# Rework of the mLSTM and pooling phase: accumulate-DMA weight splits, adaLN modulation columns spread over earlier phases, and a new order of work per head

A Trainium2 kernel in Tile, reviewed for correctness before it was run.

## The reference

~~~python
import math
import jax, jax.numpy as jnp
from jax import lax
import numpy as np
D_MODEL = 1024
BATCH = 1
SEQ = 512
DEPTH = 1
GRID_W = 64
CTX_LEN = 256
POOL_GROUPS = 4
POOL_WINDOWS = (2, 4, 8, 16)
POOL_WIDTH = D_MODEL
POOL_GROUP_DIM = POOL_WIDTH // POOL_GROUPS
M_HEADS = 4
M_HEAD_DIM = D_MODEL // M_HEADS
M_WIDTH = M_HEADS * M_HEAD_DIM
CONV_W = 3
CHUNK = 128
D_FF = -(-8 * D_MODEL // (3 * 256)) * 256
N_GATE_COLS = 4 * M_HEADS
IN_COLS = POOL_WIDTH + 4 * M_WIDTH + 2 * D_MODEL + N_GATE_COLS
EPS = 1e-6
kernel_name = "hybrid_pool_mlstm_dit_prefix"
def _rmsnorm(x, gain):
    xf = x.astype(jnp.float32)
    y = xf * lax.rsqrt(jnp.mean(xf * xf, axis=-1, keepdims=True) + EPS)
    return y.astype(x.dtype) * gain
def _modulate(x, gain, shift, scale):
    return _rmsnorm(x, gain) * (1 + scale) + shift
def _swiglu(h, w_in, w_out):
    g, u = jnp.split(h @ w_in, 2, axis=-1)
    return (jax.nn.silu(g) * u) @ w_out
def _window_sum(x, w, axis):
    n = x.shape[axis]
    cs = jnp.cumsum(x, axis=axis)
    zero = jnp.zeros_like(lax.slice_in_dim(cs, 0, 1, axis=axis))
    cs = jnp.concatenate([zero, cs], axis=axis)
    t = jnp.arange(n)
    lo = jnp.clip(t - w // 2, 0, n)
    hi = jnp.clip(t + w // 2, 0, n)
    s = jnp.take(cs, hi, axis=axis) - jnp.take(cs, lo, axis=axis)
    return s, (hi - lo).astype(x.dtype)
def _pool_mixer(u, w_pool, scale, on_grid):
    B, N, _ = u.shape
    G = POOL_GROUP_DIM
    uf = u.astype(jnp.float32)
    outs = []
    for g, w in enumerate(POOL_WINDOWS):
        ug = uf[..., g * G:(g + 1) * G]
        if on_grid:
            rows = N // GRID_W
            ug2 = ug.reshape(B, rows, GRID_W, G)
            s_r, cnt_r = _window_sum(ug2, w, 1)
            s_rc, cnt_c = _window_sum(s_r, w, 2)
            mean = (s_rc / (cnt_r[:, None] * cnt_c[None, :])[None, :, :, None]).reshape(B, N, G)
        else:
            s, cnt = _window_sum(ug, w, 1)
            mean = s / cnt[None, :, None]
        outs.append(jnp.einsum('bnc,cd->bnd', (mean - ug).astype(u.dtype), w_pool[g]))
    return jnp.concatenate(outs, axis=-1) * scale
def _short_conv(x, w, b):
    n = x.shape[1]
    pad = CONV_W // 2
    xp = jnp.pad(x, ((0, 0), (pad, pad), (0, 0)))
    y = b
    for j in range(CONV_W):
        y = y + xp[:, j:j + n] * w[j]
    return y
def _to_heads(a):
    B, N, _ = a.shape
    return a.reshape(B, N, M_HEADS, M_HEAD_DIM).transpose(0, 2, 1, 3).astype(jnp.float32)
def _flip_t(a):
    return jnp.flip(a, axis=2)
def _mlstm_prepare(q, k, v, gates_pre, conv_w, conv_b, b_gates):
    qk = jax.nn.silu(_short_conv(jnp.concatenate([q, k], axis=-1), conv_w, conv_b))
    q, k = jnp.split(qk, 2, axis=-1)
    g = (gates_pre + b_gates).astype(jnp.float32).transpose(0, 2, 1)
    i_f, f_f, i_b, f_b = jnp.split(g, 4, axis=1)
    return _to_heads(q) * M_HEAD_DIM ** -0.5, _to_heads(k), _to_heads(v), (i_f, f_f, i_b, f_b)
def _mlstm_scan(q, k, v, i_pre, f_pre, state):
    B, H, N, dk = q.shape
    dv = v.shape[-1]
    L = CHUNK
    nc = N // L
    logf = jax.nn.log_sigmoid(f_pre)
    def to_chunks(a):
        return jnp.moveaxis(a.reshape(B, H, nc, L, *a.shape[3:]), 2, 0)
    mask = jnp.tril(jnp.ones((L, L), dtype=bool))
    def step(carry, inp):
        C0, n0, m0 = carry
        qc, kc, vc, ic, fc = inp
        b = jnp.cumsum(fc, axis=-1)
        a = b + m0[..., None]
        Dm = jnp.where(mask, b[..., :, None] - b[..., None, :] + ic[..., None, :], -jnp.inf)
        m = jnp.maximum(a, jnp.max(Dm, axis=-1))
        S = jnp.einsum('bhtd,bhsd->bhts', qc, kc) * jnp.exp(Dm - m[..., None])
        sa = jnp.exp(a - m)
        num = jnp.einsum('bhts,bhsv->bhtv', S, vc) + sa[..., None] * jnp.einsum('bhtd,bhdv->bhtv', qc, C0)
        den = jnp.sum(S, axis=-1) + sa * jnp.einsum('bhtd,bhd->bht', qc, n0)
        h = num / jnp.maximum(jnp.abs(den), jnp.exp(-m))[..., None]
        bL = b[..., -1]
        w = bL[..., None] - b + ic
        m_new = jnp.maximum(bL + m0, jnp.max(w, axis=-1))
        ws = jnp.exp(w - m_new[..., None])
        s0 = jnp.exp(bL + m0 - m_new)
        C_new = s0[..., None, None] * C0 + jnp.einsum('bhsd,bhsv->bhdv', kc * ws[..., None], vc)
        n_new = s0[..., None] * n0 + jnp.einsum('bhs,bhsd->bhd', ws, kc)
        return (C_new, n_new, m_new), h
    state, hs = lax.scan(step, state, (to_chunks(q), to_chunks(k), to_chunks(v), to_chunks(i_pre), to_chunks(logf)))
    h = jnp.moveaxis(hs, 0, 2).reshape(B, H, N, dv)
    return h, state
def _mlstm_bidir(q, k, v, gates, state_f, state_b):
    i_f, f_f, i_b, f_b = gates
    h_f, st_f = _mlstm_scan(q, k, v, i_f, f_f, state_f)
    h_b, st_b = _mlstm_scan(_flip_t(q), _flip_t(k), _flip_t(v), _flip_t(i_b), _flip_t(f_b), state_b)
    return h_f + _flip_t(h_b), st_f, st_b
def _mlstm_readout(h, o, gain):
    B, H, N, dh = h.shape
    h = h.transpose(0, 2, 1, 3)
    h = h * lax.rsqrt(jnp.mean(h * h, axis=-1, keepdims=True) + EPS)
    h = h.reshape(B, N, H * dh).astype(o.dtype) * gain
    return h * jax.nn.sigmoid(o)
def _token_mixer(a_lat, a_ctx, w_in, b_gates, conv_w, conv_b, w_pool, pool_scale, mh_gain, w_out, with_ctx_out):
    split_at = np.cumsum([POOL_WIDTH, M_WIDTH, M_WIDTH, M_WIDTH, M_WIDTH, D_MODEL, D_MODEL]).tolist()
    p_lat = jnp.split(a_lat @ w_in, split_at, axis=-1)
    p_ctx = jnp.split(a_ctx @ w_in, split_at, axis=-1)
    qc, kc, vc, gc = _mlstm_prepare(p_ctx[1], p_ctx[2], p_ctx[3], p_ctx[7], conv_w, conv_b, b_gates)
    ql, kl, vl, gl = _mlstm_prepare(p_lat[1], p_lat[2], p_lat[3], p_lat[7], conv_w, conv_b, b_gates)
    B = a_ctx.shape[0]
    state0 = (jnp.zeros((B, M_HEADS, M_HEAD_DIM, M_HEAD_DIM), jnp.float32),
              jnp.zeros((B, M_HEADS, M_HEAD_DIM), jnp.float32),
              jnp.zeros((B, M_HEADS), jnp.float32))
    h_ctx, st_f, st_b = _mlstm_bidir(qc, kc, vc, gc, state0, state0)
    h_lat, _, _ = _mlstm_bidir(ql, kl, vl, gl, st_f, st_b)
    def merge(p, h, on_grid):
        pool_out = _pool_mixer(p[0], w_pool, pool_scale, on_grid)
        m_out = _mlstm_readout(h, p[4], mh_gain)
        y = jax.nn.sigmoid(p[5]) * pool_out + jax.nn.sigmoid(p[6]) * m_out
        return y @ w_out
    mix_lat = merge(p_lat, h_lat, True)
    mix_ctx = merge(p_ctx, h_ctx, False) if with_ctx_out else None
    return mix_lat, mix_ctx
def setup_inputs(seed: int = 0) -> dict:
    key = jax.random.key(seed)
    ks = jax.random.split(key, 24)
    def nrm(k, shape, scale):
        return jax.random.normal(k, shape, jnp.float32) * scale
    G = POOL_GROUP_DIM
    gi = nrm(ks[11], (DEPTH, 2, M_HEADS), 0.1)
    gf = jnp.linspace(3.0, 6.0, M_HEADS, dtype=jnp.float32) + nrm(ks[12], (DEPTH, 2, M_HEADS), 0.1)
    b_gates = jnp.stack([gi, gf], axis=2).reshape(DEPTH, N_GATE_COLS)
    return {
        "x": nrm(ks[0], (BATCH, SEQ, D_MODEL), 1.0),
        "c": nrm(ks[1], (BATCH, D_MODEL), 1.0),
        "ctx": nrm(ks[2], (BATCH, CTX_LEN, D_MODEL), 1.0),
        "c_ctx": nrm(ks[3], (D_MODEL,), 1.0),
        "norm_mix": 1.0 + nrm(ks[4], (DEPTH, D_MODEL), 0.02),
        "norm_ffn": 1.0 + nrm(ks[5], (DEPTH, D_MODEL), 0.02),
        "norm_final": 1.0 + nrm(ks[6], (D_MODEL,), 0.02),
        "w_ada": nrm(ks[7], (DEPTH, D_MODEL, 6 * D_MODEL), 0.5 * D_MODEL ** -0.5),
        "b_ada": nrm(ks[8], (DEPTH, 6 * D_MODEL), 0.01),
        "w_in": nrm(ks[9], (DEPTH, D_MODEL, IN_COLS), D_MODEL ** -0.5),
        "b_gates": b_gates,
        "conv_w": nrm(ks[13], (DEPTH, CONV_W, 2 * M_WIDTH), CONV_W ** -0.5),
        "conv_b": nrm(ks[14], (DEPTH, 2 * M_WIDTH), 0.01),
        "w_pool": nrm(ks[15], (DEPTH, POOL_GROUPS, G, G), G ** -0.5),
        "pool_scale": 1.0 + nrm(ks[16], (DEPTH, POOL_WIDTH), 0.1),
        "mh_gain": 1.0 + nrm(ks[17], (DEPTH, M_WIDTH), 0.02),
        "w_out": nrm(ks[18], (DEPTH, D_MODEL, D_MODEL), D_MODEL ** -0.5),
        "w_ffn_in": nrm(ks[19], (DEPTH, D_MODEL, 2 * D_FF), D_MODEL ** -0.5),
        "w_ffn_out": nrm(ks[20], (DEPTH, D_FF, D_MODEL), D_FF ** -0.5),
    }
def reference(x, c, ctx, c_ctx, norm_mix, norm_ffn, norm_final, w_ada, b_ada, w_in, b_gates, conv_w, conv_b,
              w_pool, pool_scale, mh_gain, w_out, w_ffn_in, w_ffn_out):
    xc = ctx
    for l in range(DEPTH):
        last = l == DEPTH - 1
        mod = jax.nn.silu(c) @ w_ada[l] + b_ada[l]
        mod_c = jax.nn.silu(c_ctx) @ w_ada[l] + b_ada[l]
        sh1, sc1, g1, sh2, sc2, g2 = jnp.split(mod[:, None, :], 6, axis=-1)
        csh1, csc1, cg1, csh2, csc2, cg2 = jnp.split(mod_c, 6)
        a_lat = _modulate(x, norm_mix[l], sh1, sc1)
        a_ctx = _modulate(xc, norm_mix[l], csh1, csc1)
        mix_lat, mix_ctx = _token_mixer(a_lat, a_ctx, w_in[l], b_gates[l], conv_w[l], conv_b[l], w_pool[l],
                                        pool_scale[l], mh_gain[l], w_out[l], not last)
        x = x + g1 * mix_lat
        x = x + g2 * _swiglu(_modulate(x, norm_ffn[l], sh2, sc2), w_ffn_in[l], w_ffn_out[l])
        if not last:
            xc = xc + cg1 * mix_ctx
            xc = xc + cg2 * _swiglu(_modulate(xc, norm_ffn[l], csh2, csc2), w_ffn_in[l], w_ffn_out[l])
    return _rmsnorm(x, norm_final)
_drawn_inputs = setup_inputs
def setup_inputs(seed=0):
    import zlib
    import numpy as np
    out = dict(_drawn_inputs(seed))
    spreads = {}
    factors = {'ctx': 4.666,
     'norm_mix': 8.0,
     'norm_ffn': 8.0,
     'norm_final': 7.788,
     'b_ada': 5.3,
     'conv_w': 12.936,
     'conv_b': 64.0,
     'pool_scale': 3.336,
     'mh_gain': 64.0,
     'c_ctx': 4.465}
    for name, (base, spread) in spreads.items():
        noise = np.random.default_rng([zlib.crc32(name.encode()), seed]).standard_normal(out[name].shape)
        drawn = base * np.exp(spread * noise) if base else spread * noise
        out[name] = __import__('jax').numpy.asarray(drawn.astype(out[name].dtype))
    for name, factor in factors.items():
        out[name] = (out[name] * factor).astype(out[name].dtype)
    return out
~~~

## The kernel before

This version passed the check below.

Parts that the change does not touch are left out, as marked.

~~~python
import itertools
import math
from contextlib import ExitStack
import numpy as np
import concourse.bass as bass
import concourse.tile as tile
from concourse import mybir
from concourse._compat import with_exitstack
F32 = mybir.dt.float32
F32R = mybir.dt.float32r
AF = mybir.ActivationFunctionType
ALU = mybir.AluOpType
PSUM = bass.MemoryType.PSUM
DRAM = bass.MemoryType.DRAM
P = 128
D = 1024
KT = D // P
T = 512
TC = 256
NTOK = (T + TC) // P
H = 4
DH = 256
DFF = 2816
FT = DFF // P
EPS = 1e-6
NEG = -1.0e30
NG = 16
BUFS = {"a": 24, "tmp": 7, "kq": 7, "q": 4, "E": 6, "Sp": 10, "m": 7, "pm": 4, "act": 16, "x1": 8, "oh": 5, "ol": 5}
LINE = 256
NEXT = 48
WMAX = KT // 2 * (DH + NG)
PBW = 15 * 71
FIRST = (24, 40, 25, 41, 26, 42)
C_NM, C_NF, C_NFIN = 0, 8, 16
C_CW, C_CB = 24, 72
C_PS, C_MG, C_C, C_CC, C_BA = 88, 96, 104, 112, 120
NPAR = 168
U0, Q0, K0, O0, G5, G6 = 0, 8, 16, 24, 32, 40
WARM = (32, 2, 2, 2, 5)
NOSYNC = mybir.DependencyInfo(mybir.DependencyClass.NoSync, mybir.DependencyReason.DATA)
@with_exitstack
def layer_kernel(ctx: ExitStack, tc, xT, cT, w0, w1, wv0, wv, wada_a, wada_b, par, crow, bg, wpool,
                 wout, wffi, wffo, icnt, consts, out):
    nc = tc.nc
    V = nc.vector
    cnt = [0]
    pools, homes, stacks = {}, {}, {}
    def open_pool(name, tags, side="left"):
        st = ExitStack()
        p = st.enter_context(tc.tile_pool(name=name, bufs=1, side=side, reuse_waits="tile"))
# ... lines 51 to 56 left out
    def tl(tag, shape, dtype=F32, bufs=1, align=None):
        cnt[0] += 1
        return homes[tag].tile(shape, dtype, name=f"{tag}_{cnt[0]}", tag=tag, bufs=bufs, align_bytes=align)
    def S(tag, dtype=F32):
        return tl(tag, [P, T], dtype, BUFS[tag], LINE)
    ps = ctx.enter_context(tc.tile_pool(name="ps", bufs=4, space=PSUM))
    dram = ctx.enter_context(tc.tile_pool(name="dram", bufs=1, space=DRAM))
    def PS(tag="ps"):
        cnt[0] += 1
        return ps.tile([P, 512], F32, name=f"{tag}{cnt[0]}", tag=tag, bufs=4)
    open_pool("main", ("wr", "wh", "wl", "tmp", "small", "rc", "rc2"))
    open_pool("ap", ("a",), "right")
    open_pool("xs", ("x",), "right")
    open_pool("vg", ("vh", "vl", "gate"))
    open_pool("hgp", ("hg",))
    open_pool("st", ("cx", "ada", "rs"))
    def small(shape, nm, dtype=F32, home="small"):
        return homes[home].tile(shape, dtype, name=nm, tag=nm, bufs=1)
    def tanh_half(out_, in_):
        nc.scalar.activation(out_, in_, AF.Tanh, scale=0.5)
    def gated(out_, t, x):
        V.scalar_tensor_tensor(out_, t, 1.0, x, ALU.add, ALU.mult)
    parm = small([P, NPAR], "parm")
    nc.sync.dma_start(parm, par)
    def pcol(base, j):
        return parm[:, base + j:base + j + 1]
    mhalf = small([P, 8], "mhalf")
    V.memset(mhalf, -0.5)
    sil = small([P, KT, 32], "sil")
    V.memset(sil, 0.0)
    warm = small([P, P], "warm", home="x")
    V.memset(warm, 0.0)
    sg, hc = small([P, 16], "sg"), small([P, 16], "hc")
    V.tensor_scalar(hc, parm[:, C_C:C_C + 16], 0.5, None, ALU.mult)
    tanh_half(sg, parm[:, C_C:C_C + 16])
    for j in range(2):
        gated(sil[:, :, j], sg[:, j * 8:(j + 1) * 8], hc[:, j * 8:(j + 1) * 8])
    bsc1 = small([P, KT], "bsc1")
    V.tensor_scalar(bsc1, parm[:, C_BA + 8:C_BA + 16], 1.0, None, ALU.add)
    bnf1 = small([P, KT], "bnf1")
    V.tensor_scalar(bnf1, parm[:, C_BA + 32:C_BA + 40], 1.0, None, ALU.add)
    half_ps = small([P, KT], "half_ps")
    V.tensor_scalar(half_ps, parm[:, C_PS:C_PS + KT], -0.5, None, ALU.mult)
    quarter_mg = small([P, KT], "quarter_mg")
    V.tensor_scalar(quarter_mg, parm[:, C_MG:C_MG + KT], 0.25, None, ALU.mult)
    x_sb, x_sb2 = [], []
    for k in range(0, KT, 2):
# ... lines 104 to 106 left out
        x_sb += [xx[:, :T], xx[:, T:]]
    ones = small([P, P], "ones")
    nc.gpsimd.memset(ones, 1.0)
    ident = small([P, P], "ident")
    nc.sync.dma_start(ident, consts[:, :P])
    wbank = PS("pat")
    def keep_warm(n, zero):
        for i in range(n):
            nc.tensor.matmul(wbank[:, :zero.shape[-1]], zero, zero, start=True, stop=True)
    keep_warm(WARM[0], warm)
    def wide(tag, bufs=2):
        return tl(tag, [P, D], F32R, bufs, LINE)
    def wload(src, n, dst=None, skip=0):
        raw = tl("wr", [P, WMAX], F32, 3)
        nc.sync.dma_start(raw[:, :n], src)
        if dst is None:
            wh, wl = (tl(t, [P, WMAX], F32R, 2, LINE)[:, skip:skip + n] for t in ("wh", "wl"))
            nc.scalar.copy(wh, raw[:, :n])
            V.tensor_sub(wl, raw[:, :n], wh.bitcast(F32))
            return [(wh[:, i * P:(i + 1) * P], wl[:, i * P:(i + 1) * P]) for i in range(n // P)], wh, wl
        if dst == "wide":
            h, l = (wide(t)[:, skip:skip + n] for t in ("gh", "gl"))
            split(raw[:, :n], h, l)
            return [(h[:, i * P:(i + 1) * P], l[:, i * P:(i + 1) * P]) for i in range(n // P)], None, None
        if isinstance(dst, str):
            dst = (dst, dst)
        parts = []
        for c in range(0, n, T):
            m = min(T, n - c)
            h, l = (S(t, F32R) for t in dst)
            nc.scalar.copy(h[:, :m], raw[:, c:c + m])
            V.tensor_sub(l[:, :m], raw[:, c:c + m], h[:, :m].bitcast(F32))
            parts += [(h[:, i * P:(i + 1) * P], l[:, i * P:(i + 1) * P]) for i in range(m // P)]
        return parts, None, None
    def split(src, h, l):
        nc.scalar.copy(h, src)
        V.tensor_sub(l, src, h.bitcast(F32))
        return h, l
    def tsplit(src, tag):
        return split(src, S(tag, F32R), S(tag, F32R))
    def mm3(dst, wparts, aparts, first=True, last=True, on=False):
        n = len(wparts)
        for i, ((wh, wl), (ah, al)) in enumerate(zip(wparts, aparts)):
            nc.tensor.matmul(dst, wh, ah, start=first and i == 0, stop=False, skip_group_check=on)
            nc.tensor.matmul(dst, wh, al, start=False, stop=False, skip_group_check=on)
            nc.tensor.matmul(dst, wl, ah, start=False, stop=last and i == n - 1, skip_group_check=on)
    def vload(src, n, i):
        _, wh, wl = wload(src[:, i * 4 * n:(i + 1) * 4 * n], 4 * n, skip=min(NEXT, WMAX - 4 * n))
        return [(wh[:, c * n:(c + 1) * n], wl[:, c * n:(c + 1) * n]) for c in range(4)]
    def kt(q, k):
        return tuple(t[:, k * TC:(k + 1) * TC] for t in q)
    def quarter(q):
        return [kt(q, k) for k in range(4)]
    def ptiles(h, l, o=0):
        return [(h[:, o + i * P:o + (i + 1) * P], l[:, o + i * P:o + (i + 1) * P]) for i in range(4)]
    banks = []
    class Seven:
        def __init__(self, src, ops):
            self.src, self.ops = src, ops
        def prepare(self, j):
            src = self.src(j)
            a = tl("wr", [P, WMAX], F32, 3)[:, :D]
            b = tl("ur", [P, D], F32, 2)
            nc.sync.dma_start(b, src[1])
            nc.sync.dma_start(a, src[0])
            a11, a12, a21, a22 = a[:, :T], a[:, T:], b[:, :T], b[:, T:]
            p = {}
            def direct(nm, w, dram=None):
                h, l = S("oh", F32R), S("ol", F32R)
                nc.scalar.copy(h, w)
                if dram is None:
                    V.tensor_sub(l, w, h.bitcast(F32))
                else:
                    nc.scalar.activation(l, w, AF.Copy, scale=-1.0)
                    nc.gpsimd.dma_start(l, dram, accum_op=ALU.add)
                p[nm] = ptiles(h, l)
            def summed(names, o, h, l):
# ... lines 184 to 193 left out
            yield
            direct("A12", a12, src[0][:, T:])
            yield
            V.tensor_add(s3, a11, a21)
            V.tensor_add(s4, s2, a12)
            yield
            summed(("S3", "S4"), D, *(tl(t, [P, WMAX], F32R, 2, LINE)[:, :D] for t in ("wh", "wl")))
            yield
            direct("A22", a22, src[1][:, T:])
            yield p
        def prepared(self, j):
# ... lines 205 to 207 left out
        def front(self, j, p):
# ... lines 209 to 212 left out
            yield
            mm3(w, p["S1"], ops["N1"])
            q = S("tmp")
            nc.scalar.copy(q[:, :TC], w)
            yield
            mm3(x, p["S2"], ops["N2"], first=False, on=True)
            V.tensor_add(y, x, q[:, :TC])
            yield
            mm3(z, p["A12"], ops["B21"], first=False, on=True)
            s = S("tmp")
            self.first(s, z)
            yield p, x, y, q, s
        def back(self, j, p, x, y, q, s):
            self.begin(j)
            mm3(x, p["S3"], self.ops["T3"], first=False, on=True)
            V.tensor_add(q[:, TC:], x, q[:, :TC])
            yield
            mm3(y, p["S4"], self.ops["B22"], first=False, on=True)
            self.later(j, s, y, q)
            yield
            mm3(x, p["A22"], self.ops["T4"], first=False, on=True)
            self.done(j, s, x, q)
            yield
        def run(self, lo, hi, p=None):
            prev = None
            early = p is not None
            p = p or self.prepared(lo)
            for j in range(lo, hi + 1):
                f = self.front(j, p) if j < hi else None
                if early:
                    next(f)
# ... lines 244 to 247 left out
                if f and not early:
                    next(f)
                    next(f)
                early = False
                next(b, None)
                if f:
# ... lines 254 to 258 left out
    class SumSq:
        q = None
        def __init__(self, urgent=()):
            self.urgent = urgent
            self.n = {}
            self.last = {}
        def add(self, src, c):
            n = self.n[c.start] = self.n.get(c.start, 0) + 1
            if self.q is None:
                self.q = S("tmp")
            if n == 1:
                nc.scalar.activation(self.q[:, c], src, AF.Square)
                return
            sq = S("tmp")
            nc.scalar.activation(sq[:, c], src, AF.Square)
            if n == KT and c.start in self.urgent:
                self.last[c.start] = sq
# ... lines 276 to 301 left out
    ALL = slice(0, T)
    HALF = (slice(0, T // 2), slice(T // 2, T))
# ... lines 304 to 321 left out
    def mod_cols(k, rows):
# ... lines 323 to 329 left out
        V.tensor_scalar(sm[:, k, :], both[:, 1, :], bsc1[:, k:k + 1], pcol(C_NM, k), ALU.add, ALU.mult)
    def modulate(src, r, scale, shift, h, l, between=None):
        t1 = S("tmp")
        t1 = t1[:, :src.shape[-1]]
# ... lines 334 to 418 left out
    for k in range(KT):
# ... lines 420 to 427 left out
        if k < 4:
            nc.sync.dma_start(cxt[k], cT[:, k * 512:(k + 1) * 512])
            for e in range(2):
                stc.add(c_sb[2 * k + e], slice(0, TC))
        if k == 4:
            sd = stc.rstd_cols(slice(0, TC))
        if k == 5:
            nc.scalar.copy(rs_c[:, :TC], stc.rstd_rows(sd, slice(0, TC)))
        if k == KT - 2:
            wv_first = vload(wv0, DH + NG, 0)
        if k in (5, 6):
            ctx_quad(4 * (k - 5))
# ... lines 440 to 444 left out
    manual.__exit__(None, None, None)
    wv_first += vload(wv0, DH + NG, 1)
    acc0 = dict(zip(FIRST, acc0))
    close_pool("st")
    open_pool("g2", ("sg", "ur", "oh", "ol"))
    def conv_part(acc, n, j, dsts=None):
        y = S("tmp")
        nc.scalar.activation(y[:, :n], acc[:, :n], AF.Identity, bias=pcol(C_CB, j), scale=pcol(C_CW, 16 + j))
        V.scalar_tensor_tensor(y[:, 1:n], acc[:, 0:n - 1], pcol(C_CW, j), y[:, 1:n], ALU.mult, ALU.add)
        V.scalar_tensor_tensor(y[:, 0:n - 1], acc[:, 1:n], pcol(C_CW, 32 + j), y[:, 0:n - 1], ALU.mult, ALU.add)
        s = S("tmp")
        tanh_half(s[:, :n], y[:, :n])
        gated(y[:, :n], s[:, :n], y[:, :n])
        return split(y[:, :n], *dsts) if dsts else tsplit(y, "kq")
    def lat_tile(idx):
        if idx in acc0:
            return acc0[idx]
        acc = PS()
        mm3(acc, wload(w1[idx], D)[0], aT)
        return acc
    def crow_setup():
        t = tl("pb", [P, PBW], F32, 2)
        nc.sync.dma_start(crow_s, crow.broadcast_to([P, D]))
        tanh_half(t[:, :D], crow_s)
        gated(crow_s, t[:, :D], crow_s)
    def queries(h):
        return [conv_part(lat_tile(Q0 + 2 * h + dk), T, 2 * h + dk,
                          [tl("q", [P, T + NEXT], F32R, BUFS["q"], LINE)[:, NEXT:] for _ in range(2)]) for dk in range(2)]
    def keys(h):
        ks = []
        kch, kcl = S("kq", F32R), S("kq", F32R)
        for dk in range(2):
            w = wload(w1[K0 + 2 * h + dk], D, None if h else "Sp")[0]
            acc, acc2 = PS(), PS()
            mm3(acc[:, :TC], w, acT)
            mm3(acc2, w, aT)
            o = dk * TC
            ch, cl = conv_part(acc, TC, KT + 2 * h + dk, (kch[:, o:o + TC], kcl[:, o:o + TC]))
            lh, ll = conv_part(acc2, T, KT + 2 * h + dk)
            ks.append([(a[:, i * P:(i + 1) * P], b[:, i * P:(i + 1) * P])
                       for a, b, m in ((ch, cl, 2), (lh, ll, 4)) for i in range(m)])
        return ks
    def pooled(j):
        w = (2, 4, 8, 16)[j // 2]
        R, W0 = 8, 64
        lw, rw = w // 2, w // 2 - 1
        wid = W0 + lw + rw
        rl, rr = (lw, rw) if w <= 8 else (0, 0)
        def view(t, r, c):
            return t[:, :r * c].rearrange("p (r c) -> p r c", r=r)
        def pb(r, c):
            return view(tl("pb", [P, PBW], F32, 2), r, c)
        n = R + rl + rr
        A = view(tl("pa", [P, PBW]), n, wid)
        nc.gpsimd.memset(A, 0.0)
        nc.sync.dma_start(A[:, rl:rl + R, lw:lw + W0], ud[j].rearrange("p (r c) -> p r c", r=R))
        steps = [1] + [2 ** (i + 1) for i in range({2: 0, 4: 1, 8: 2, 16: 3}[w])]
        cur = A
        if w <= 8:
            for st in steps:
                B = pb(n - st, wid)
                V.tensor_add(B, cur[:, 0:n - st, :], cur[:, st:n, :])
                cur, n = B, n - st
        else:
            while n > 1:
                B = pb(n // 2, wid)
# ... lines 511 to 513 left out
        for st in steps:
            B = pb(n, cw - st)
# ... lines 516 to 524 left out
        return tsplit(mean, "pm")
    def pool_mix(g, pp):
        parts, _, _ = wload(wpool[g], 2 * DH)
        ys = []
        for e in range(2):
            acc = PS()
            mm3(acc, [parts[2 * i + e] for i in range(2)], pp)
            y1 = S("tmp")
            nc.scalar.activation(y1, acc, AF.Copy, scale=half_ps[:, 2 * g + e:2 * g + e + 1])
            ys.append(y1)
        return ys
    def tanh_tile(idx, tag):
        s = S(tag)
        tanh_half(s, lat_tile(idx))
        return s
    def mgate(j):
        s = tanh_tile(O0 + j, "m")
        V.tensor_scalar(s, s, 1.0, None, ALU.add)
        mgs[j] = s
        yield
        gated(s, tanh_tile(G6 + j, "tmp"), s)
        yield
    mgs = [None] * KT
    def mgate_all(j):
        for _ in mgate(j):
            pass
    late = iter(range(16, 48))
    def late_mod(n, behind):
        for i in itertools.islice(late, n):
            wa = tl("pb", [P, PBW], F32, 2)
            nc.sync.dma_start(wa[:, :D], wada_b[i])
            with tc.issue_after(behind.ins):
                V.scalar_tensor_tensor(wa[:, :D], wa[:, :D], 0.5, crow_s, ALU.mult, ALU.mult,
                                       accum_out=mods[:, i:i + 1])
    maskF, maskB = (small([P, P], n, home="gate") for n in ("maskF", "maskB"))
    for i, t in ((2, maskF), (3, maskB)):
        nc.sync.dma_start(t, consts[:, i * P:(i + 1) * P])
    cst = S("tmp")
    nc.sync.dma_start(cst, consts[:, 4 * P:8 * P])
    triU, triL, sel127, sel0 = (cst[:, i * P:(i + 1) * P] for i in range(4))
    def atok(i):
        src = acT if i < 2 else aT
        i -= 0 if i < 2 else 2
        return [(h[:, i * P:(i + 1) * P], l[:, i * P:(i + 1) * P]) for h, l in src]
    bgt = small([P, NG], "bgt", home="gate")
    nc.sync.dma_start(bgt, bg.broadcast_to([P, NG]))
    gif = small([P, 2, 2, 6, H], "gif", home="gate")
    def values(h, wp=None):
        n = DH + NG if h == 0 else DH
        if wp is None:
            wp = vload(wv[h - 1], n, 0) + vload(wv[h - 1], n, 1)
        vh = tl("vh", [P, NTOK, DH + 2], F32R)
        vl = tl("vl", [P, NTOK, DH + 2], F32R)
        nc.gpsimd.memset(vh[:, :, DH:DH + 1].bitcast(F32), 1.0)
        nc.gpsimd.memset(vh[:, :, DH + 1:DH + 2].bitcast(F32), 0.0)
        nc.gpsimd.memset(vl[:, :, DH:DH + 2].bitcast(F32), 0.0)
        accs = {}
        for i, half in ((2, 0), (3, 0), (4, 0), (2, 1), (3, 1), (4, 1), (5, 0), (5, 1), (0, 0), (0, 1), (1, 0), (1, 1)):
            if half == 0:
                accs[i] = PS()
            acc = accs[i]
            for kk in range(4 * half, 4 * half + 4):
                (wh, wl), (ah, al) = wp[kk], atok(i)[kk]
                nc.tensor.matmul(acc[:, :n], ah, wh, start=kk == 0, stop=False)
                nc.tensor.matmul(acc[:, :n], ah, wl, start=False, stop=False)
                nc.tensor.matmul(acc[:, :n], al, wh, start=False, stop=kk == KT - 1)
            if half == 0:
                continue
            if h == 0:
                gsrc = acc[:, DH:DH + NG].rearrange("p (d c h) -> p d c h", d=2, c=2)
                bsrc = bgt.rearrange("p (d c h) -> p d c h", d=2, c=2)
                for d, j in ((0, i), (1, 1 - i if i < 2 else 7 - i)):
                    V.tensor_add(gif[:, :, d, j, :], gsrc[:, d], bsrc[:, d])
            nc.scalar.copy(vh[:, i, :DH], acc[:, :DH])
            low = V.tensor_sub(vl[:, i, :DH], acc[:, :DH], vh[:, i, :DH].bitcast(F32))
            if h:
                late_mod(1, low)
        return vh, vl
    NGC = 2 * 6 * H
    def gates():
        def E(nm, shape=(P, 2, 6, H)):
            return small(list(shape), nm, home="gate")
        def flat(t):
            return t.rearrange("p d j h -> p (d j h)")
# ... lines 609 to 612 left out
        V.scalar_tensor_tensor(ab, gf, -1.0, gf, ALU.mult, ALU.max)
        nc.scalar.activation(u, ab, AF.Exp, scale=-1.0)
        V.tensor_scalar(w, u, 2.0, None, ALU.add)
        V.reciprocal(w, w)
        V.tensor_mul(w, w, u)
        V.tensor_mul(w2, w, w)
        V.tensor_scalar(pl, w2, 1.0 / 15.0, None, ALU.mult)
        for c in (13.0, 11.0, 9.0, 7.0, 5.0, 3.0):
            V.scalar_tensor_tensor(pl, pl, 1.0 / c, w2, ALU.add, ALU.mult)
        V.scalar_tensor_tensor(pl, pl, 1.0, w, ALU.add, ALU.mult)
        V.tensor_scalar(lf, gf, 0.0, None, ALU.min)
        V.scalar_tensor_tensor(lf, pl, -2.0, lf, ALU.mult, ALU.add)
        yield
        hn = NGC // 2
        acc = PS("pat")
        nc.tensor.matmul(acc[:, 0:hn], triU, lf[:, 0:hn], start=True, stop=True)
        nc.tensor.matmul(acc[:, hn:NGC], triL, lf[:, hn:NGC], start=True, stop=True)
        b = E("g_b")
# ... lines 631 to 670 left out
        rd = dram.tile([32, P], F32, name="rd")
        nc.sync.dma_start(rd, rows)
        acc = PS("pat")
        for k in range(4):
            i = k // 2 * 16 + k % 2
            nc.tensor.matmul(acc[:, k * P:(k + 1) * P], ident[:32, i:i + 1].broadcast_to([32, P]), rows, start=True, stop=True)
        sa0 = S("E")
        V.tensor_copy(sa0, acc)
# ... lines 679 to 681 left out
        V.tensor_add(flat(em), flat(b), flat(Mr))
        nc.scalar.activation(flat(em), flat(em), AF.Exp, scale=-1.0)
        G = free[4]
        ws = E("g_ws", (P, 2, 2, 4, H))
# ... lines 686 to 692 left out
                    V.tensor_sub(wj[:, d, 0:j, :], G[:, d, 0:j, :], m0[:, d, j:j + 1, :].broadcast_to([P, j, H]))
                    nc.scalar.activation(wj[:, d, 0:j, :], wj[:, d, 0:j, :], AF.Exp)
                    V.tensor_scalar(wj[:, d, 0:j, :], wj[:, d, 0:j, :], 1.0 / 64.0, None, ALU.mult)
        yield dict(g=g, gx=gx, m0=m0, c1=c1, em=em, ws=ws, rd=rd, sa0=sa0)
    ud = dram.tile([KT, P, T], F32, name="ud")
    td = dram.tile([KT, P, T], F32, name="td")
    gd = dram.tile([3, P, T], F32, name="gd")
    class Pool(Seven):
        def first(self, s, z):
            tanh_half(s[:, :TC], z)
        def begin(self, j):
            pass
        def later(self, j, s, y, q):
            tanh_half(s[:, TC:], y)
            nc.sync.dma_start(td[j], s)
        def done(self, j, s, x, q):
            nc.scalar.copy(q[:, :TC], x)
            nc.sync.dma_start(ud[j], q)
    for j in range(3):
        s, t = S("tmp"), S("tmp")
        tanh_half(s, acc0[O0 + j])
        tanh_half(t, acc0[G6 + j])
        V.tensor_scalar(s, s, 1.0, None, ALU.add)
        gated(s, t, s)
        nc.sync.dma_start(gd[j], s)
    sum_rest(1)
    sevens = Pool(lambda j: (w1[G5 + j], w1[U0 + j]), {
        "B11": [tuple(t[:, :TC] for t in aT[k]) for k in range(4)],
        "B21": [tuple(t[:, :TC] for t in aT[k]) for k in range(4, 8)],
        "B22": [tuple(t[:, TC:] for t in aT[k]) for k in range(4, 8)],
        "N1": quarter(N1), "N2": quarter(N2), "T3": quarter(T3), "T4": quarter(T4)})
    for e in (0, 3, 1, 2):
        for i in range(2):
            sum_split(i, e)
    v = values(0, wv_first)
    gen = gates()
    next(gen)
    close_pool("xs")
    open_pool("g3", ("gh", "gl"), "right")
    banks[:] = [PS() for _ in range(4)] + [PS("pat") for _ in range(4)]
    sevens.run(0, KT)
    for n in ("g3", "g2", "hgp"):
        close_pool(n)
    open_pool("mix", ("m", "pm", "pa", "pb"), "right")
    open_pool("kqp", ("kq", "q"))
    open_pool("att", ("Sp", "E"))
    crow_s = small([P, D], "crow_s", home="pa")
    def decays(h, gt, th):
        sa, msk = gt["sa0"] if h + th == 0 else S("E"), S("tmp")
        if h + th:
            nc.sync.dma_start(sa.rearrange("p (d j t) -> p d j t", d=2, j=2),
                              gt["rd"].rearrange("(o d h j) t -> h o d j t", o=1, d=2, h=H)
                              [h][:, :, 2 * th:2 * th + 2, :].broadcast_to([P, 2, 2, P]))
        for d, m in ((0, maskF), (1, maskB)):
            nc.gpsimd.tensor_add(msk[:, d * 256:(d + 1) * 256].rearrange("p (j t) -> p j t", j=2),
                                 sa[:, d * 256:(d + 1) * 256].rearrange("p (j t) -> p j t", j=2),
                                 m.rearrange("p (o t) -> p o t", o=1).broadcast_to([P, 2, P]))
        Es = []
        for d in range(2):
            j0 = 2 + 2 * th if d == 0 else 4 - 2 * th
            def col(nm, j):
                return gt[nm][:, d, j, h:h + 1]
            near, far = (0, 1) if d == 0 else (1, 0)
            blk = lambda t, e: t[:, d * 256 + e * P:d * 256 + (e + 1) * P]
            E = S("E")
# ... lines 758 to 767 left out
    def attention(h, qs, ks, vals, gt, fill):
        vh, vl = vals
        ss, rst = (tl(n, [P, 4], F32, 2) for n in ("ss", "rst"))
        mt = [S("m") for _ in range(2)]
        for e in range(2):
            mT[2 * h + e] = mt[e]
        def scores(th, dec):
            sa, Es = dec
            own = 1 + th
            parts = [[{} for _ in range(NTOK)] for _ in range(2)]
            for pr in (0, 1, 2):
                acc = PS("pat")
                for e in range(2):
                    for dk in range(2):
                        qh, ql = (z[:, th * 256:(th + 1) * 256] for z in qs[dk])
                        kh, kl = ks[dk][2 * pr + e]
                        o = acc[:, e * 256:(e + 1) * 256]
                        nc.tensor.matmul(o, kh, qh, start=dk == 0, stop=False)
                        nc.tensor.matmul(o, kh, ql, start=False, stop=False)
                        nc.tensor.matmul(o, kl, qh, start=False, stop=dk == 1)
                for d in range(2):
                    j0 = 2 + 2 * th if d == 0 else 4 - 2 * th
                    if pr == own:
                        St, n = Es[d], 3 * P
# ... lines 792 to 795 left out
                        where = ((0, 0, 0), (0, 1, P), (1, 1, 2 * P)) if d == 0 else ((0, 0, 0), (1, 0, P), (1, 1, 2 * P))
                    elif pr == 0 or (pr < own if d == 0 else pr > own):
                        St, n = S("tmp"), 4 * P
                        for e in range(2):
                            src = 2 * pr + e
                            jp = src if d == 0 else (1 - src if src < 2 else 7 - src)
                            V.scalar_tensor_tensor(St[:, e * 256:(e + 1) * 256], acc[:, e * 256:(e + 1) * 256],
                                                   gt["ws"][:, (j0 - 2) // 2, d, jp, h:h + 1],
                                                   sa[:, d * 256:(d + 1) * 256], ALU.mult, ALU.mult)
                        where = tuple((e, t, e * 256 + t * P) for e in range(2) for t in range(2))
                    else:
                        continue
                    Sh, Sl = S("Sp", F32R), S("Sp", F32R)
                    split(St[:, :n], Sh[:, :n], Sl[:, :n])
                    for e, t, c in where:
                        parts[d][2 * pr + e][t] = (Sh[:, c:c + P], Sl[:, c:c + P])
            return parts
        def apply(th, parts):
            hs = []
            for t in range(2):
                i = 2 * th + t
                av, rec = [], []
                for d in range(2):
                    acc = PS("pat")
                    srcs = [s for s in range(NTOK) if t in parts[d][s]]
                    for n, s in enumerate(srcs):
                        sh_, sl_ = parts[d][s][t]
                        o = acc[:, :DH + 2]
                        nc.tensor.matmul(o, sh_, vh[:, s, :], start=n == 0, stop=False)
                        nc.tensor.matmul(o, sh_, vl[:, s, :], start=False, stop=False)
                        nc.tensor.matmul(o, sl_, vh[:, s, :], start=False, stop=n == len(srcs) - 1)
                    r = tl("rec", [P, 1], F32, 6)
                    j = 2 + i if d == 0 else 5 - i
                    V.tensor_max(r, acc[:, DH:DH + 1], gt["em"][:, d, j, h:h + 1])
                    V.scalar_tensor_tensor(r, acc[:, DH:DH + 1], -1.0, r, ALU.mult, ALU.max)
                    V.reciprocal(r, r)
                    av.append(acc)
                    rec.append(r)
                hb = S("tmp")
                nc.scalar.activation(hb[:, :DH], av[1][:, :DH], AF.Copy, scale=rec[1])
                hh = hb[:, DH:2 * DH]
                V.scalar_tensor_tensor(hh, av[0][:, :DH], rec[0], hb[:, :DH], ALU.mult, ALU.add)
                nc.scalar.activation(hb[:, :DH], hh, AF.Square, accum_out=ss[:, i:i + 1])
                hs.append(hh)
            c2 = slice(2 * th, 2 * th + 2)
            V.tensor_scalar(ss[:, c2], ss[:, c2], 1.0 / DH, EPS, ALU.mult, ALU.add)
            nc.gpsimd.tensor_tensor(rst[:, c2], ss[:, c2], mhalf[:, :2], ALU.pow)
            for t in range(2):
                done = V.tensor_scalar(hs[t], hs[t], rst[:, 2 * th + t:2 * th + t + 1], None, ALU.mult)
            late_mod(2 if h or th else 0, done)
            return th, hs
        def turn(th, hs):
            tp = PS("pat")
            for t in range(2):
                for e in range(2):
                    nc.tensor.transpose(tp[:, e * 256 + t * P:e * 256 + (t + 1) * P], hs[t][:, e * P:(e + 1) * P], ident)
            for e in range(2):
                nc.scalar.activation(mt[e][:, th * 256:(th + 1) * 256], tp[:, e * 256:(e + 1) * 256], AF.Copy,
                                     scale=quarter_mg[:, 2 * h + e:2 * h + e + 1])
        p0 = scores(0, decays(h, gt, 0))
        dec = decays(h, gt, 1)
        next(fill)
        a0 = apply(0, p0)
        p1 = scores(1, dec)
        next(fill)
        turn(*a0)
        a1 = apply(1, p1)
        return lambda: turn(*a1)
    for t in ("ss", "rst", "rec"):
        homes[t] = homes["pa"]
    yd = dram.tile([6, P, T], F32, name="yd")
    ylast = []
    def finish(j, y1, mg):
        V.tensor_mul(mg, mg, mT[j])
        V.tensor_add(y1, y1, mg)
        if j < 6:
            nc.sync.dma_start(yd[j], y1)
        else:
            ylast.append(y1)
    ys = [None] * KT
    def y_split(j):
        y = S("tmp")
        nc.sync.dma_start(y, yd[j])
        ys[j] = tsplit(y, "act")
    crow_setup()
    def gd_tile(j):
        if mgs[j] is None:
            mgs[j] = S("m")
            nc.sync.dma_start(mgs[j], gd[j])
    def td_tile(j):
        t = S("tmp")
        nc.sync.dma_start(t, td[j])
        return t
    for h in range(H):
        if h == 0:
            k_ = keys(0)
            gt = next(gen)
            q_ = queries(0)
        else:
            v = values(h)
        rest = attention(h, q_, k_, v, gt, mgate(3 + h))
        if h == H - 1:
            for n in ("att", "kqp", "vg"):
                close_pool(n)
            open_pool("late1", ("act", "oh", "ol", "gh", "gl"))
            for j in range(6):
                y_split(j)
        pp = [pooled(2 * h + e) for e in range(2)]
        if h == 0:
            q1 = queries(1)
        rest()
        if h == H - 1:
            mgate_all(KT - 1)
        yb = pool_mix(h, pp)
        tg = [td_tile(2 * h + e) for e in range(2)]
        for e in range(2):
            gd_tile(2 * h + e)
            gated(yb[e], tg[e], yb[e])
            finish(2 * h + e, yb[e], mgs[2 * h + e])
        if h < H - 1:
            q_, k_ = queries(h + 1) if h else q1, keys(h + 1)
    lb = small([P, 32], "lb")
    V.tensor_add(lb, mods[:, 16:48], parm[:, C_BA + 16:C_BA + 48])
    g1, sh2, g2 = lb[:, 0:8], lb[:, 8:16], lb[:, 24:32]
    sc2 = small([P, 8], "sc2")
    V.tensor_add(sc2, mods[:, 32:40], bnf1)
    V.tensor_mul(sc2, sc2, parm[:, C_NF:C_NF + 8])
    for j in (6, 7):
        ys[j] = S("act", F32R), S("act", F32R)
        nc.scalar.copy(ys[j][0], ylast[j - 6])
        ylow = V.tensor_sub(ys[j][1], ylast[j - 6], ys[j][0].bitcast(F32))
    close_pool("mix")
    close_pool("ap")
    open_pool("late2", ("x1", "hp"), "right")
    open_pool("late3", ("sg", "ur"))
    def half(parts, c):
        return [(h[:, c], l[:, c]) for h, l in parts]
    st1 = SumSq((T // 2,))
    SumSq.free = True
    x1 = []
    for j in range(KT):
# ... lines 937 to 939 left out
    def proj_out(j, w, c, acc=None):
        if acc is None:
            acc = PS()
            mm3(acc[:, c], w, half(ys, c))
        V.scalar_tensor_tensor(x1[j][:, c], acc[:, c], g1[:, j:j + 1], x1[j][:, c], ALU.mult, ALU.add)
        for c_ in ((c,) if c != ALL else HALF):
            st1.add(x1[j][:, c_], c_)
    NW = 4
    accs = []
    for j in range(2):
        accs.append((PS(), wload(wout[j], D)[0]))
        mm3(accs[j][0], accs[j][1][:6], ys[:6], last=False)
    with tc.issue_after(ylow.ins):
        w23 = [wload(wout[j], D, "wide")[0] for j in (2, 3)]
    for j, (acc, w) in enumerate(accs):
        mm3(acc, w[6:], ys[6:], first=False)
        proj_out(j, None, ALL, acc)
    for j in range(2, NW):
        proj_out(j, w23[j - 2], ALL)
    with tc.issue_after(ylow.ins):
        wo = {j: wload(wout[j], D, ("oh", "ol") if j < NW + 2 else None)[0] for j in range(NW, KT)}
    hp = [tl("hp", [P, NEXT + 7 * D], F32R, 2, LINE) for _ in range(2)]
    B11, B21, B22, N1, N2, T3, T4 = ([t[:, NEXT + i * D:NEXT + (i + 1) * D] for t in hp] for i in range(7))
    B12 = None
    def hpart(c):
# ... lines 965 to 984 left out
    def whole_at(nm, k):
        return whole[nm][k // 2][:, k % 2 * TC:(k % 2 + 1) * TC]
    def total(dst, f):
        for i in range(2):
            f(i)
# ... lines 990 to 997 left out
    class Gated(Seven):
# ... lines 999 to 1002 left out
        def later(self, j, s, y, q):
            nc.scalar.activation(s[:, TC:], y, AF.Silu)
            V.scalar_tensor_tensor(s[:, TC:], q[:, TC:], -1.0, s[:, TC:], ALU.mult, ALU.mult)
        def done(self, j, s, x, q):
            V.scalar_tensor_tensor(s[:, :TC], x, -1.0, s[:, :TC], ALU.mult, ALU.mult)
            split(s, *act[j])
# ... lines 1009 to 1021 left out
    NP = 3
# ... lines 1023 to 1030 left out
    class Half:
        def __init__(self, j, c):
            self.c, (self.wg, self.wu, self.dst) = c, pw[j]
            tag = "pat" if j == 2 else "ps"
            self.accg, self.accu, self.s = PS(tag)[:, :TC], PS(tag)[:, :TC], S("tmp")
        def gate(self):
            mm3(self.accg, self.wg, hpart(self.c))
        def up(self):
# ... lines 1039 to 1110 left out
    def ffn_out(j, c, w, c0, c1, acc=None):
# ... lines 1112 to 1115 left out
        if c1 == FT:
            st2.add(x1[j][:, c], c)
            if (j, c) != (KT - 1, HALF[1]):
                gain(j, HALF.index(c))
    def wchunk(j, c0, c1, dst=None, skip=0):
        return wload(wffo[j][:, c0 * P:c1 * P], (c1 - c0) * P, dst, skip)[0]
    for c0, c1 in ((0, 8), (8, 15)):
# ... lines 1123 to 1166 left out
def _cols(w, n=P):
    K, N = w.shape
# ... lines 1169 to 1188 left out
def kernel(**inputs):
# ... lines 1190 to 1229 left out
    args = [nc.dram_tensor(k, v.shape, mybir.dt.from_np(v.dtype), kind="ExternalInput").ap() for k, v in arrays.items()]
    args.append(nc.dram_tensor("out_0", (P, KT * T), F32, kind="ExternalOutput").ap())
# ... lines 1232 to 1237 left out
~~~

## The change

The change takes load off the Vector engine in the attention phase. The low halves of the key and value weights of heads 1 to 3 are now made by a negated ScalarE copy plus an accumulating GpSimd DMA, and the head normalisation scale moves to ScalarE. The SiLU of the conditioning row is prepared before the pool projections, so part of the late adaLN column work runs behind them, using `wr` buffers. Queries, pooling, keys and the merge are reordered per head so that TensorE has work while the attention tail finishes.

~~~diff
--- before.py
+++ after.py
@@ -118,12 +118,16 @@
         return tl(tag, [P, D], F32R, bufs, LINE)
     def wload(src, n, dst=None, skip=0):
         raw = tl("wr", [P, WMAX], F32, 3)
         nc.sync.dma_start(raw[:, :n], src)
-        if dst is None:
+        if dst is None or dst == "added":
             wh, wl = (tl(t, [P, WMAX], F32R, 2, LINE)[:, skip:skip + n] for t in ("wh", "wl"))
             nc.scalar.copy(wh, raw[:, :n])
-            V.tensor_sub(wl, raw[:, :n], wh.bitcast(F32))
+            if dst is None:
+                V.tensor_sub(wl, raw[:, :n], wh.bitcast(F32))
+            else:
+                nc.scalar.activation(wl, raw[:, :n], AF.Copy, scale=-1.0)
+                nc.gpsimd.dma_start(wl, src, accum_op=ALU.add)
             return [(wh[:, i * P:(i + 1) * P], wl[:, i * P:(i + 1) * P]) for i in range(n // P)], wh, wl
         if dst == "wide":
             h, l = (wide(t)[:, skip:skip + n] for t in ("gh", "gl"))
             split(raw[:, :n], h, l)
@@ -149,10 +153,10 @@
         for i, ((wh, wl), (ah, al)) in enumerate(zip(wparts, aparts)):
             nc.tensor.matmul(dst, wh, ah, start=first and i == 0, stop=False, skip_group_check=on)
             nc.tensor.matmul(dst, wh, al, start=False, stop=False, skip_group_check=on)
             nc.tensor.matmul(dst, wl, ah, start=False, stop=last and i == n - 1, skip_group_check=on)
-    def vload(src, n, i):
-        _, wh, wl = wload(src[:, i * 4 * n:(i + 1) * 4 * n], 4 * n, skip=min(NEXT, WMAX - 4 * n))
+    def vload(src, n, i, dst=None):
+        _, wh, wl = wload(src[:, i * 4 * n:(i + 1) * 4 * n], 4 * n, dst, min(NEXT, WMAX - 4 * n))
         return [(wh[:, c * n:(c + 1) * n], wl[:, c * n:(c + 1) * n]) for c in range(4)]
     def kt(q, k):
         return tuple(t[:, k * TC:(k + 1) * TC] for t in q)
     def quarter(q):
@@ -224,9 +228,9 @@
             yield p, x, y, q, s
         def back(self, j, p, x, y, q, s):
             self.begin(j)
             mm3(x, p["S3"], self.ops["T3"], first=False, on=True)
-            V.tensor_add(q[:, TC:], x, q[:, :TC])
+            self.sub = V.tensor_add(q[:, TC:], x, q[:, :TC])
             yield
             mm3(y, p["S4"], self.ops["B22"], first=False, on=True)
             self.later(j, s, y, q)
             yield
@@ -462,9 +466,9 @@
         acc = PS()
         mm3(acc, wload(w1[idx], D)[0], aT)
         return acc
     def crow_setup():
-        t = tl("pb", [P, PBW], F32, 2)
+        t = tl("wr", [P, WMAX], F32, 3)
         nc.sync.dma_start(crow_s, crow.broadcast_to([P, D]))
         tanh_half(t[:, :D], crow_s)
         gated(crow_s, t[:, :D], crow_s)
     def queries(h):
@@ -473,9 +477,9 @@
     def keys(h):
         ks = []
         kch, kcl = S("kq", F32R), S("kq", F32R)
         for dk in range(2):
-            w = wload(w1[K0 + 2 * h + dk], D, None if h else "Sp")[0]
+            w = wload(w1[K0 + 2 * h + dk], D, "added" if h else "Sp")[0]
             acc, acc2 = PS(), PS()
             mm3(acc[:, :TC], w, acT)
             mm3(acc2, w, aT)
             o = dk * TC
@@ -548,11 +552,11 @@
     def mgate_all(j):
         for _ in mgate(j):
             pass
     late = iter(range(16, 48))
-    def late_mod(n, behind):
+    def late_mod(n, behind, among=False):
         for i in itertools.islice(late, n):
-            wa = tl("pb", [P, PBW], F32, 2)
+            wa = tl("wr", [P, WMAX], F32, 3) if among else tl("pb", [P, PBW], F32, 2)
             nc.sync.dma_start(wa[:, :D], wada_b[i])
             with tc.issue_after(behind.ins):
                 V.scalar_tensor_tensor(wa[:, :D], wa[:, :D], 0.5, crow_s, ALU.mult, ALU.mult,
                                        accum_out=mods[:, i:i + 1])
@@ -571,9 +575,9 @@
     gif = small([P, 2, 2, 6, H], "gif", home="gate")
     def values(h, wp=None):
         n = DH + NG if h == 0 else DH
         if wp is None:
-            wp = vload(wv[h - 1], n, 0) + vload(wv[h - 1], n, 1)
+            wp = vload(wv[h - 1], n, 0, "added") + vload(wv[h - 1], n, 1, "added")
         vh = tl("vh", [P, NTOK, DH + 2], F32R)
         vl = tl("vl", [P, NTOK, DH + 2], F32R)
         nc.gpsimd.memset(vh[:, :, DH:DH + 1].bitcast(F32), 1.0)
         nc.gpsimd.memset(vh[:, :, DH + 1:DH + 2].bitcast(F32), 0.0)
@@ -704,8 +708,9 @@
             pass
         def later(self, j, s, y, q):
             tanh_half(s[:, TC:], y)
             nc.sync.dma_start(td[j], s)
+            late_mod(1, self.sub, True)
         def done(self, j, s, x, q):
             nc.scalar.copy(q[:, :TC], x)
             nc.sync.dma_start(ud[j], q)
     for j in range(3):
@@ -728,16 +733,17 @@
     gen = gates()
     next(gen)
     close_pool("xs")
     open_pool("g3", ("gh", "gl"), "right")
+    crow_s = small([P, D], "crow_s", home="gate")
+    crow_setup()
     banks[:] = [PS() for _ in range(4)] + [PS("pat") for _ in range(4)]
     sevens.run(0, KT)
     for n in ("g3", "g2", "hgp"):
         close_pool(n)
     open_pool("mix", ("m", "pm", "pa", "pb"), "right")
     open_pool("kqp", ("kq", "q"))
     open_pool("att", ("Sp", "E"))
-    crow_s = small([P, D], "crow_s", home="pa")
     def decays(h, gt, th):
         sa, msk = gt["sa0"] if h + th == 0 else S("E"), S("tmp")
         if h + th:
             nc.sync.dma_start(sa.rearrange("p (d j t) -> p d j t", d=2, j=2),
@@ -837,13 +843,13 @@
                 V.scalar_tensor_tensor(hh, av[0][:, :DH], rec[0], hb[:, :DH], ALU.mult, ALU.add)
                 nc.scalar.activation(hb[:, :DH], hh, AF.Square, accum_out=ss[:, i:i + 1])
                 hs.append(hh)
             c2 = slice(2 * th, 2 * th + 2)
-            V.tensor_scalar(ss[:, c2], ss[:, c2], 1.0 / DH, EPS, ALU.mult, ALU.add)
+            done = V.tensor_scalar(ss[:, c2], ss[:, c2], 1.0 / DH, EPS, ALU.mult, ALU.add)
             nc.gpsimd.tensor_tensor(rst[:, c2], ss[:, c2], mhalf[:, :2], ALU.pow)
             for t in range(2):
-                done = V.tensor_scalar(hs[t], hs[t], rst[:, 2 * th + t:2 * th + t + 1], None, ALU.mult)
-            late_mod(2 if h or th else 0, done)
+                nc.scalar.activation(hs[t], hs[t], AF.Copy, scale=rst[:, 2 * th + t:2 * th + t + 1])
+            late_mod((1, 1, 0, 0)[h], done)
             return th, hs
         def turn(th, hs):
             tp = PS("pat")
             for t in range(2):
@@ -876,45 +882,49 @@
     def y_split(j):
         y = S("tmp")
         nc.sync.dma_start(y, yd[j])
         ys[j] = tsplit(y, "act")
-    crow_setup()
     def gd_tile(j):
         if mgs[j] is None:
             mgs[j] = S("m")
             nc.sync.dma_start(mgs[j], gd[j])
     def td_tile(j):
         t = S("tmp")
         nc.sync.dma_start(t, td[j])
         return t
+    def both_pooled(h):
+        return [pooled(2 * h + e) for e in range(2)]
+    def mixed(h, pp):
+        yb = pool_mix(h, pp)
+        tg = [td_tile(2 * h + e) for e in range(2)]
+        for e in range(2):
+            gd_tile(2 * h + e)
+            gated(yb[e], tg[e], yb[e])
+            finish(2 * h + e, yb[e], mgs[2 * h + e])
     for h in range(H):
         if h == 0:
             k_ = keys(0)
             gt = next(gen)
             q_ = queries(0)
         else:
+            if h == H - 1:
+                pp = both_pooled(h)
             v = values(h)
         rest = attention(h, q_, k_, v, gt, mgate(3 + h))
-        if h == H - 1:
+        if h < H - 1:
+            q_ = queries(h + 1)
+            rest()
+            pp = both_pooled(h)
+            k_ = keys(h + 1)
+        else:
             for n in ("att", "kqp", "vg"):
                 close_pool(n)
             open_pool("late1", ("act", "oh", "ol", "gh", "gl"))
             for j in range(6):
                 y_split(j)
-        pp = [pooled(2 * h + e) for e in range(2)]
-        if h == 0:
-            q1 = queries(1)
-        rest()
-        if h == H - 1:
             mgate_all(KT - 1)
-        yb = pool_mix(h, pp)
-        tg = [td_tile(2 * h + e) for e in range(2)]
-        for e in range(2):
-            gd_tile(2 * h + e)
-            gated(yb[e], tg[e], yb[e])
-            finish(2 * h + e, yb[e], mgs[2 * h + e])
-        if h < H - 1:
-            q_, k_ = queries(h + 1) if h else q1, keys(h + 1)
+            rest()
+        mixed(h, pp)
     lb = small([P, 32], "lb")
     V.tensor_add(lb, mods[:, 16:48], parm[:, C_BA + 16:C_BA + 48])
     g1, sh2, g2 = lb[:, 0:8], lb[:, 8:16], lb[:, 24:32]
     sc2 = small([P, 8], "sc2")
~~~

## The check

The check is the build for the chip, then a run in the instruction-level simulator with its race detector on. The run must end, and the outputs must be finite and agree with the reference within bounds. The ways it can end:

A. it passes
B. a data race: two accesses to the same memory (SBUF, PSUM or DRAM) that nothing orders, a PSUM bank conflict among them
C. a semaphore race: a wait that different increments can meet, or an increment or clear that is not ordered with a wait and can change what the wait sees
D. deadlock or hang: instructions wait on each other for ever, whether the build finds the cycle, the simulator stops, or the run times out
E. NaN or inf turns up in an output or on the way
F. wrong values: finite, but they differ from the reference by more than the check allows
G. a read of memory that was never written or still holds another tile's data, or an access out of bounds
H. the build refuses the kernel: no space, an operand or instruction that the hardware rules do not allow, or a check of the builder such as low-precision accumulation
I. the chip stops the program with an error

## The review, before the run

**Late modulation columns (least trusted).** `late = iter(range(16, 48))` holds 32 indices. Each `late_mod(n, …)` takes `n` of them and writes `accum_out=mods[:, i:i + 1]`. After the head loop, `V.tensor_add(lb, mods[:, 16:48], …)` reads all 32 columns, so the calls must sum to 32.

Before the change:
- `values(h)` for h=1..3 has six `half == 1` trips each, giving 18.
- `apply` with `2 if h or th else 0` gives 2 for head 0 and 4 for each of heads 1 to 3, giving 14.
- The total is 32, exactly.

After the change:
- `Pool.later` calls `late_mod(1, self.sub, True)` once per `back`. `sevens.run(0, KT)` has 8 of those, giving 8.
- `values` is unchanged at 18.
- `late_mod((1, 1, 0, 0)[h], done)` runs for th=0 and th=1, giving 2+2+0+0 = 4.
- The total is 30.

Indices 46 and 47 are never drawn. `islice` does not complain, and no visible line drains `late` afterwards. A tuple of `(1, 1, 1, 0)` would have given 32.

`g2 = lb[:, 24:32]` comes from columns 40..47, so `g2` for feature tiles 6 and 7 is built from unwritten `mods` columns. Never-written SBUF holds NaN in the simulator. That NaN enters `lb`, then x1 for tiles 6 and 7. The final RMS sum over all tiles then carries it to every output.

Two things could alter this. The allocation of `mods` is not shown: if it is zeroed, the result is finite but wrong. A hidden `late_mod` call would fill the gap, but the old visible count matched 32 exactly, so one is unlikely. If `mods` sits in the long-lived `small` home, as its use suggests, an earlier tile's bytes are not expected there.

**`added` weight split.** `wl` is written as F32R(-raw) by ScalarE, then `nc.gpsimd.dma_start(wl, src, accum_op=ALU.add)` adds the source. Rounding is symmetric, so this gives raw minus `wh`. `direct` already used the same pair. Shapes match: 1024 columns for keys and for values with h≥1. The value skip is min(48, 64)=48, so 48+1024 fits in 1088. An accumulating DMA from GpSimd is the allowed route in the Trainium skill's "DMA: Bandwidth & Descriptors". Tile orders the ACT write, the DMA and the matmul on `wl`. Safe.

**`crow_s` lifetime.** It moves to the `gate` home and `crow_setup()` runs before `sevens.run`. Its last reader is in `values(3)`, before `close_pool("vg")`. Safe. It adds 4 KiB per partition to the early phases, whose hidden sizes cannot be summed fully. In the attention phase the bytes only move from `pa`.

**`wr` slots.** There are three, now shared by `prepare`, `crow_setup` and `late_mod(…, True)`. The STT waits for its DMA and is queued behind `self.sub`, which is issued earlier in the same `back`. Every dependency points to earlier code, so no cycle appears.

**Other slots.**
- `q` has 4: `queries(h+1)` follows all scores of head h.
- `kq` has 7: `keys` needs 6, after attention.
- `pm` has 4: head 3's pooled tiles start after `mixed(2, …)` has consumed the previous four.
- `m` peaks at 5 of 7.
- `tmp`: two `hb` tiles live until `rest()`, leaving 5 for `queries` or `y_split`.

**Reordering.** `yd[0..5]` are all stored by `mixed(2, …)` before the `y_split` calls. At head 3, `rest()` after the pool closes uses only `tmp`, `ident`, `quarter_mg`, PSUM and `mt`. `mixed` still follows `rest`, so `mT` is written before `finish`.

**Head scale on ScalarE.** `AF.Copy` with a [P,1] scale, in place, matches the existing `scale=rec[1]` form. Taking `done` from the `ss` op only moves an issue edge. Safe.

**PSUM.** Bank tags and accumulation groups are unchanged.

Chances: A 6%, B 2%, C 1%, D 3%, E 61%, F 6%, G 16%, H 4%, I 1%.

Forecast: E

## The result

The version read memory that it had not written, or went out of bounds.

~~~text
RuntimeError: Attempt to read data for sbuf tensor mods_148 (id: 23) accessed memory that's partially uninitialized
~~~

## The repair

A later version passed the same check. Against the failing version:

~~~diff
--- before.py
+++ after.py
@@ -842,19 +842,19 @@
                 hh = hb[:, DH:2 * DH]
                 V.scalar_tensor_tensor(hh, av[0][:, :DH], rec[0], hb[:, :DH], ALU.mult, ALU.add)
                 nc.scalar.activation(hb[:, :DH], hh, AF.Square, accum_out=ss[:, i:i + 1])
                 hs.append(hh)
             c2 = slice(2 * th, 2 * th + 2)
             done = V.tensor_scalar(ss[:, c2], ss[:, c2], 1.0 / DH, EPS, ALU.mult, ALU.add)
             nc.gpsimd.tensor_tensor(rst[:, c2], ss[:, c2], mhalf[:, :2], ALU.pow)
             for t in range(2):
                 nc.scalar.activation(hs[t], hs[t], AF.Copy, scale=rst[:, 2 * th + t:2 * th + t + 1])
-            late_mod((1, 1, 0, 0)[h], done)
+            late_mod((1, 1, 1, 0)[h], done)
             return th, hs
         def turn(th, hs):
             tp = PS("pat")
             for t in range(2):
                 for e in range(2):
                     nc.tensor.transpose(tp[:, e * 256 + t * P:e * 256 + (t + 1) * P], hs[t][:, e * P:(e + 1) * P], ident)
             for e in range(2):
                 nc.scalar.activation(mt[e][:, th * 256:(th + 1) * 256], tp[:, e * 256:(e + 1) * 256], AF.Copy,
                                      scale=quarter_mg[:, 2 * h + e:2 * h + e + 1])
~~~

## Why

The fault is a budget of modulation columns that no longer adds up. `late = iter(range(16, 48))` holds 32 indices. Each `late_mod(n, …)` draws `n` of them with `itertools.islice(late, n)` and writes one column per index through `accum_out=mods[:, i:i + 1]`. No line shown ties the calls to the columns read later; the numbers passed in must sum to at least 32 (once `late` is empty, a further call draws nothing).

The version that passed summed exactly:
- `values(h)` calls `late_mod(1, low)` on each `half == 1` trip when `h` is not 0. Six trips for three heads make 18.
- `late_mod(2 if h or th else 0, done)` gave 2 for head 0 and 4 for each of heads 1 to 3, which is 14.

The change spread the work differently:
- `Pool.later` gained `late_mod(1, self.sub, True)`. `sevens.run(0, KT)` handles eight tiles, so this draws 8.
- `values` still draws 18.
- `late_mod((1, 1, 0, 0)[h], done)` runs once for each `th`, so it draws 2 + 2 + 0 + 0 = 4.

The sum is 30. The iterator yields indices in order, so 16 to 45 are drawn and 46 and 47 never are. A short draw from an iterator raises no error, and the build raised none either.

After the head loop, `V.tensor_add(lb, mods[:, 16:48], parm[:, C_BA + 16:C_BA + 48])` reads all 32 columns. Thirty of them have been written and two have not. That fits the message: the tensor is `mods_148`, and the access is "partially uninitialized". The simulator stopped at the read, so no NaN travelled on to an output.

The repair changes one line, `late_mod((1, 1, 1, 0)[h], done)`. Head 2 now draws one column for each of its two `th` values, so the attention calls give 6 and the sum is 8 + 18 + 6 = 32. Columns 46 and 47 are computed before `lb` reads them.

This is a cure and does not merely silence the check. Clearing `mods` beforehand would also have removed the message, but it would have left two columns of `g2` without their product of `wada_b` and the conditioning row (not run). The printed diff holds no other changed line. Since the repaired version passed, the rest of the change did not cause this failure: the `"added"` weight split, the earlier `crow_setup()`, the use of `wr` slots, the ScalarE head scale and the new order per head.

The message names the tensor but neither the instruction nor the columns. Placing the read at the `lb` addition rests on the count, and on the one-line repair that restores the count. The allocation of `mods` and some lines of `Seven.run` are left out. The eight calls from `later` follow from the tiles `td[j]` that must be stored, and the passing run agrees with that number.

## On a chip

Yes. By the code, columns 46 and 47 would never be computed, so `g2` for feature tiles 6 and 7 would come from whatever bytes lay in `mods`, and the final RMS normalisation over all features would carry the error to every tile. What bytes a chip would hold there is not shown, and no chip run is shown.

## The review in hindsight

The review found the cause: the totals 32 before and 30 after, the two missing indices 46 and 47, and even the tuple `(1, 1, 1, 0)` that the repair uses. The deciding step was to sum the draws from `late` over every call site and compare them with the width of `mods[:, 16:48]`.

It chose the wrong letter. The step that went wrong is "That NaN enters `lb`, then x1 for tiles 6 and 7." It assumed without checking that the read itself would be allowed, so that the damage would first show as a NaN. The run shows that the simulator refused this read of `mods`.

The review gave G 16% and argued against it with "an earlier tile's bytes are not expected there". That argument weighs stale bytes alone, although the choice also names memory that was never written. Its own text placed the first wrong event at the `lb` addition, a read of unwritten columns, and that is the description of G.

## What to carry to other kernels

When work is drawn from a shared iterator at several call sites, sum the draws over every trip after each redistribution and compare the total with the range that is read at the end. Items left over in an iterator raise no error, so the gap may first show where the result is consumed. When a tile is partly unwritten, the simulator may stop at the read, as it did here, before a NaN reaches an output. Repair the count, because a cleared buffer would only hide missing work.
